# A change to a kernel

A Trainium2 kernel in Tile. Each change is traced through the code before it is run; then its result is given, and at the end why.

## The inputs

From the reference program:

~~~python
D_MODEL = 1024
BATCH = 1
SEQ = 256
DEPTH = 1
CHUNK = 64
Q_BLOCK = 128
MEM_LEN = 256
EPS = 1e-6
DA_HEADS = 4
DA_QK_DIM = D_MODEL // 16
DA_V_DIM = 2 * DA_QK_DIM
DA_QK_COLS = DA_HEADS * 2 * DA_QK_DIM
DA_WIDTH = DA_HEADS * DA_V_DIM
GLA_HEADS = 4
GLA_K_DIM = D_MODEL // 16
GLA_V_DIM = D_MODEL // 8
GLA_QK_COLS = GLA_HEADS * GLA_K_DIM
GLA_WIDTH = GLA_HEADS * GLA_V_DIM
GLA_GATE_RANK = 16
GLA_TAU = 16.0
MIX_WIDTH = DA_WIDTH + GLA_WIDTH
IN_WIDTH = 2 * DA_QK_COLS + DA_WIDTH + 2 * GLA_QK_COLS + 2 * GLA_WIDTH + GLA_GATE_RANK
CROSS_HEADS = 4
CROSS_DIM = D_MODEL // CROSS_HEADS
N_GROUPS = 4
EXPERTS_PER_GROUP = 8
N_EXPERTS = N_GROUPS * EXPERTS_PER_GROUP
TOP_K = 2
D_EXPERT = D_MODEL // 2
EXPERT_BLOCK = 128
HEAD_DIM = 64
MOBA_HEADS = 8
MOBA_BLOCK = 256
MOBA_TOPK = 3
MOBA_Q_CHUNK = 8
DSA_HEADS = 8
DSA_TOPK = 256
DSA_Q_CHUNK = 16
IDX_HEADS = 8
IDX_DIM = 64
X_HEADS = 4
X_HEAD_DIM = 128
ROPE_THETA = 10000.0
RMS_EPS = 1e-6
N_BRANCH = 3
NEG_INF = -jnp.inf
def setup_inputs(seed=0):
    out = dict(first_inputs(seed))
    for name, value in second_inputs(seed + 1).items():
        if name != "x":
            out[name + "_2"] = value
    return out
def setup_inputs(seed=0):
    import zlib
    import numpy as np
    out = dict(_drawn_inputs(seed))
    spreads = {}
    factors = {'da_q_norm': 3.73,
     'lambda_k2': 5.096,
     'da_out_norm': 2.812,
     'gla_gate_b': 3.104,
     'gla_out_norm': 3.799,
     'norm_cross': 8.0,
     'norm_mem': 8.0,
     'cross_q_norm': 8.0,
     'cross_k_norm': 6.621,
     'b_group': 8.0,
     'b_expert': 4.527,
     'g_in_2': 7.54,
     'b_merge_2': 8.0,
     'g_mem_2': 8.0,
     'g_final_2': 2.67}
    for name, (base, spread) in spreads.items():
        noise = np.random.default_rng([zlib.crc32(name.encode()), seed]).standard_normal(out[name].shape)
        drawn = base * np.exp(spread * noise) if base else spread * noise
        out[name] = __import__('jax').numpy.asarray(drawn.astype(out[name].dtype))
    for name, factor in factors.items():
        out[name] = (out[name] * factor).astype(out[name].dtype)
    return out
~~~

## The kernel

This version passes the check below. Parts that the changes do not touch are left out, as marked.

~~~python
from contextlib import ExitStack
import numpy as np
import concourse.bass as bass
import concourse.tile as tile
from concourse import mybir
from concourse._compat import with_exitstack
F32 = mybir.dt.float32
F32R = mybir.dt.float32r
BF = mybir.dt.bfloat16
I32 = mybir.dt.int32
U8 = mybir.dt.uint8
OP = mybir.AluOpType
AF = mybir.ActivationFunctionType
AX = mybir.AxisListType
P = 128
T = 256
D = 1024
PSUM = bass.MemoryType.PSUM
NEG = -1e30
LAM_INIT = 0.8 - 0.6
PRIO = 400
MEM2_AT = (2, 3, 4)
# ... lines 23 to 30 stand in the diff
    c, m = np.zeros((P, NCST), np.float32), np.zeros((P, NMX), np.float32)
    i = np.arange(P)
    c[:, C_ID:C_ID + P] = np.eye(P, dtype=np.float32)
    same = (i[:, None] // 64) == (i[None, :] // 64)
    L = (same & (i[:, None] <= i[None, :])).astype(np.float32)
    mid = L[:, (i // 64) * 64 + 31]
    end = L[:, (i // 64) * 64 + 63]
    m[:, M_TRI:M_TRI + 128] = (L - mid) / 16
    m[:, M_TRI + 128:M_TRI + 256] = L / 16
    m[:, M_TRI + 256:M_TRI + 384] = (end - L) / 16
# ... lines 41 to 46 stand in the diff
    for tc in range(2):
        ang = (i + 128 * tc).astype(np.float32)[:, None] * inv[None].astype(np.float32)
        cos, sin = np.cos(ang), np.sin(ang)
        c[:, C_COS + 64 * tc:C_COS + 64 * tc + 64] = np.concatenate([cos, cos], 1)
        c[:, C_SIN + 64 * tc:C_SIN + 64 * tc + 64] = np.concatenate([sin, -sin], 1)
    m[:64, M_PAIR] = 1
    m[64:, M_PAIR + 1] = 1
    c[:, C_ROW] = i
# ... lines 55 to 58 left out
def tile_layers(ctx: ExitStack, tc: tile.TileContext, A, out, dbg=None, upto=99):
    nc = tc.nc
    V, S, PE, G, SP = nc.vector, nc.scalar, nc.tensor, nc.gpsimd, nc.sync
    R1, R2, R3, UT, K2A, K2B = 5, 2, 2, 7, 27, 31
    REUSE = dict(reuse_waits="tile")
    const = ctx.enter_context(tc.tile_pool(name="const", bufs=1))
    small = ctx.enter_context(tc.tile_pool(name="small", bufs=4))
    ring1 = ctx.enter_context(tc.tile_pool(name="ring1", bufs=1))
    utp = ctx.enter_context(tc.tile_pool(name="utp", bufs=1))
    wspf = ctx.enter_context(tc.tile_pool(name="wspf", bufs=1))
    kvp = ctx.enter_context(tc.tile_pool(name="kvp", bufs=1))
    pmm = ctx.enter_context(tc.tile_pool(name="pmm", bufs=4, space=PSUM))
    psm = ctx.enter_context(tc.tile_pool(name="psm", bufs=4, space=PSUM))
    st = {"ring2": None, "ring3": None, "n": 0, "floor": 10 ** 9}
    ORDER = ["u"] * 5 + ["1"] * R1 + ["u"] * (UT - 5) + ["2"] * R2 + ["3"] * R3
    def unit(dt=F32):
        if st["ring2"] is None:
# ... lines 76 to 81 stand in the diff
            return ring1.tile([P, 2048], dt, tag="w1", name="w1", bufs=R1)
        if r == "2":
            return st["ring2"].tile([P, 2048], dt, tag="w2", name="w2", bufs=R2)
        return st["ring3"].tile([P, 2048], dt, tag="w3", name="w3", bufs=R3)
# ... lines 86 to 89 left out
    def tiny(n, dt=F32):
        return small.tile([P, n], dt, tag=f"t{n}", name=f"t{n}", bufs=8)
    def k2(shape=(P, 512), dt=F32):
        return st["k2"].tile(list(shape), dt, tag="k2", name="k2")
    def ut(shape=(P, 2048), dt=F32, name="ut"):
        return utp.tile(list(shape), dt, tag="ut", name=name, bufs=UT)
# ... lines 96 to 98 left out
        if dbg is not None and name in dbg:
            SP.dma_start(dbg[name], ap)
    def open_layer(n, k2n, wn):
        st["k2"] = tc.alloc_tile_pool(name="k2" + n, bufs=k2n, **REUSE)
        st["wsp"] = tc.alloc_tile_pool(name="wsp" + n, bufs=wn, **REUSE)
# ... lines 104 to 108 left out
    cst = const.tile([P, NCST], F32, name="cst")
    for tt in range(2):
        SP.dma_start(h[:, tt], A["x"][tt * P:(tt + 1) * P])
    S.dma_start(vec_r, A["vecs"])
    S.dma_start(cst[:, :P], A["cst"][:, :P])
    mx = tc.alloc_tile_pool(name="mx", bufs=1, **REUSE)
# ... lines 115 to 117 left out
    gwx = mx.tile([17, 256], F32, name="gwx")
    lamv = mx.tile([P, 4, 64], F32, name="lamv")
    ident = cst[:, C_ID:C_ID + P]
# ... lines 121 to 126 stand in the diff
    PE.transpose(vps[:, :NVEC], vec_r, ident[:NVEC, :NVEC])
    V.tensor_copy(vec, vps[:, :NVEC])
    hb = const.tile([P, 26], F32, name="hb")
    V.tensor_scalar(hb[:, :24], vec[:, V_MERGE:V_MERGE + 24], 0.5, None, op0=OP.mult)
# ... lines 131 to 152 stand in the diff
        for tt in range(2):
            hs = h[:, tt, blk * 512:(blk + 1) * 512]
            V.tensor_tensor(hs, ps[tt], hs, op=OP.add)
# ... lines 156 to 170 stand in the diff
            S.activation(hi, ps, AF.Copy)
            V.tensor_tensor(lo, ps, hi.bitcast(F32), op=OP.subtract)
        else:
            S.activation(hi, ps, AF.Copy, scale=g)
            V.scalar_tensor_tensor(lo, ps, g, hi.bitcast(F32), op0=OP.mult, op1=OP.subtract)
    def ut_pair():
        return ut((P, 8, T), F32R, "uh"), ut((P, 8, T), F32R, "ul")
    def feature_major(xn, v0, pair=None):
        uh, ul = pair or ut_pair()
        for q in range(4):
            ps = smp((P, 2, T))
            for tt in range(2):
                for dd in range(2):
                    d = 2 * q + dd
                    PE.transpose(ps[:, dd, tt * P:(tt + 1) * P], xn[:, tt, d * P:(d + 1) * P], ident)
            for dd in range(2):
                d = 2 * q + dd
                evac_split(uh[:, d], ul[:, d], ps[:, dd], col(v0 + d))
# ... lines 189 to 195 stand in the diff
        us = []
        for k in range(k0, k0 + nd, 4):
            u = unit()
            v = u[:, :4 * n].rearrange("p (d n) -> p d n", d=4)
            SP.dma_start(v, W[k * P:(k + 4) * P, c0:c0 + n].rearrange("(d p) n -> p d n", p=P))
            us.append(v)
        return us
    def w_split(src, fill):
        d, n = src.shape[1:]
        if fill:
            wh = wspf.tile([P, d * n], F32R, tag="whf", name="whf", bufs=2)
            wl = wspf.tile([P, d * n], F32R, tag="wlf", name="wlf", bufs=2)
        else:
            wh = st["wsp"].tile([P, d * n], F32R, tag="whm", name="whm")
            wl = st["wsp"].tile([P, d * n], F32R, tag="wlm", name="wlm")
        wh = wh.rearrange("p (d n) -> p d n", d=d)
        wl = wl.rearrange("p (d n) -> p d n", d=d)
        with tc.high_priority(offset=0 if fill else max(0, min(PRIO, tc.cur_priority - st["floor"]))):
            S.activation(wh, src, AF.Copy)
            V.tensor_tensor(wl, src, wh.bitcast(F32), op=OP.subtract)
        return wh, wl
    def gemm(uT, W, c0, n, form, fill=0, nd=8, ps=None, k0=0, part=None):
        uh, ul = uT
        lo, cnt = part or (0, nd)
        nf = n // P if form == "B" else 0
        if ps is None:
            ps = [mmp((P, 2, T)) for _ in range(nf // 2)] if form == "B" else [mmp() for _ in range(2)]
        us = w_units(W, c0, n, lo, cnt, fill)
        step = 1 if fill else 2
        for k in range(0, cnt, step):
            wh, wl = w_split(us[k // 4][:, k % 4:k % 4 + step], fill)
            ds_ = [lo + k + dd for dd in range(step)]
            if form == "A":
                for tt in range(2):
                    for dd, d in enumerate(ds_):
                        o, sl = ps[tt][:, :n], slice(tt * P, (tt + 1) * P)
                        PE.matmul(o, uh[:, d, sl], wh[:, dd], start=d == 0, stop=False)
                        PE.matmul(o, uh[:, d, sl], wl[:, dd], start=False, stop=False)
                        PE.matmul(o, ul[:, d, sl], wh[:, dd], start=False, stop=d == nd - 1)
            else:
                for dd, d in enumerate(ds_):
                    for f in range(nf):
                        o, sl = ps[f // 2][:, f % 2], slice(f * P, (f + 1) * P)
                        PE.matmul(o, wh[:, dd, sl], uh[:, d], start=d == 0 and f % 2 == 0, stop=False,
                                  skip_group_check=True)
                        PE.matmul(o, wh[:, dd, sl], ul[:, d], start=False, stop=False, skip_group_check=True)
                        PE.matmul(o, wl[:, dd, sl], uh[:, d], start=False, stop=d == nd - 1, skip_group_check=True)
        return ps
    def gemm_res(uT, W):
        ps = [None, None]
        for half in range(2):
            for blk in range(2):
                ps[blk] = gemm(uT, W, blk * 512, 512, "A", ps=ps[blk], part=(4 * half, 4))
# ... lines 249 to 255 stand in the diff
    S.dma_start(wgr, A["w_gr"])
    S.dma_start(gwx, A["gwx"])
    S.dma_start(cstm, A["cstm"])
    S.dma_start(lamv, bass.AP(tensor=A["lam"].tensor, offset=A["lam"].offset, ap=[[0, P], [64, 4], [1, 64]]))
    S.dma_start(cst[:, P:], A["cst"][:, P:])
    msk = mx.tile([P, 256], U8, name="msk")
    G.tensor_copy(msk, cstm[:, M_MSK:M_MSK + 256])
    wgh, wgl = w_split(wgr.rearrange("p (d n) -> p d n", d=8), 1)
# ... lines 264 to 272 left out
    for tt in range(2):
# ... lines 274 to 277 left out
    S.activation(az, az, AF.Exp, scale=-1.0)
    S.activation(az, az, AF.Ln, bias=1.0)
    la = k2((P, 2, 256))
    V.scalar_tensor_tensor(la, z, 0.0, az, op0=OP.min, op1=OP.subtract)
# ... lines 282 to 287 left out
        V.tensor_scalar(dqT[f], dqps[f], col(V_DAQ), None, op0=OP.mult)
# ... lines 289 to 294 left out
    V.tensor_scalar(sc_q, rq, 0.125, None, op0=OP.mult)
# ... lines 296 to 299 left out
    for tt in range(2):
# ... lines 301 to 304 left out
    for tt in range(2):
        V.tensor_tensor(kn_[tt], dkps[tt].rearrange("p (a b) -> p a b", a=8),
                        rk[:, 8 * tt:8 * tt + 8, None].to_broadcast([P, 8, 64]), op=OP.mult)
    Ex = ut((P, 4, 2, T), name="Ex")
    for tt in range(2):
        for f in range(2):
            ps = smp((P, 3, P))
            PE.matmul(ps, la[:, tt, f * P:(f + 1) * P], tri, start=True, stop=True)
            S.activation(Ex[:, :3, f, tt * P:(tt + 1) * P], ps, AF.Exp)
            S.activation(Ex[:, 3, f, tt * P:(tt + 1) * P], ps[:, 0], AF.Exp, scale=-1.0)
    e_pos, e_run, e_end, e_neg = Ex[:, 0], Ex[:, 1], Ex[:, 2], Ex[:, 3]
    qps = gemm(u1, W_IN, 1536, 512, "B")
    memx = ut((P, 2, D), name="memx")
    for tt in range(2):
        SP.dma_start(memx[:, tt], A["mem"][tt * P:(tt + 1) * P])
# ... lines 320 to 326 stand in the diff
    def mem_gemm(i, part=(0, 8)):
        mem_ps[i] = gemm(mT, A["w_ckv"], i * 512, 512, "A", fill=1, ps=mem_ps.get(i), part=part)
    def mem_keys(blk):
        ps = mem_ps[blk]
        ss4 = tiny(4)
        for tt in range(2):
            for hh in range(2):
                S.activation(junk_a[:, :256], ps[tt][:, hh * 256:(hh + 1) * 256], AF.Square,
                             accum_out=ss4[:, 2 * tt + hh:2 * tt + hh + 1])
        rk = rsqrt(ss4, 1.0 / 256, 4)
        kn_ = [k2() for _ in range(2)]
        for tt in range(2):
# ... lines 339 to 341 left out
        for hh in range(2):
            pt = smp((P, 2, T))
            for tt in range(2):
                for cc in range(2):
                    PE.transpose(pt[:, cc, tt * P:(tt + 1) * P], kn_[tt][:, hh * 256 + cc * P:hh * 256 + (cc + 1) * P],
                                 ident)
            for cc in range(2):
                S.activation(kT[2 * blk + hh][:, cc], pt[:, cc], AF.Copy, scale=col(V_CK + cc))
    def mem_values(blk):
        ps = mem_ps[2 + blk]
        for tt in range(2):
            vv[tt][blk] = k2()
            S.activation(vv[tt][blk], ps[tt], AF.Copy)
    dkT = []
    for tt in range(2):
        ps = smp((P, 4, P))
        for hd in range(4):
            PE.transpose(ps[:, hd], kn_[tt][:, 2 * hd:2 * hd + 2].rearrange("p a b -> p (a b)"), ident)
        x = k2((P, 4, P))
        S.activation(x, ps, AF.Copy, scale=col(V_DAK))
        dkT.append(x)
    lt = mx.tile([P, 64], F32, name="lt")
    ld = tiny(2)
    for j in range(2):
        V.tensor_tensor_reduce(lt, lamv[:, 2 * j], lamv[:, 2 * j + 1], 1.0, 0.0, OP.mult, OP.add, ld[:, j:j + 1])
# ... lines 367 to 370 left out
    pTd, r8s, smt = [], [], []
    def diff_scores(tt):
# ... lines 373 to 394 left out
        for hd in range(4):
            for s in range(2):
                j = 2 * hd + s
                S.activation(sm[hd][s], sm[hd][s], AF.Exp, bias=nb[:, j:j + 1],
                             scale=sc_q[:, 8 * tt + j:8 * tt + j + 1], accum_out=s8[:, j:j + 1])
# ... lines 400 to 404 left out
        for hd in range(4):
# ... lines 406 to 422 left out
        V.scalar_tensor_tensor(o, qps[0], 0.125, e, op0=OP.mult, op1=OP.mult)
    for o, e in ((kn, e_neg), (kp, e_pos), (kd, e_end)):
        V.tensor_tensor(o, qps[1], e, op=OP.mult)
    gv = [k2() for _ in range(2)]
    vps2 = gemm(u1, W_IN, 2048, 512, "A")
    for tt in range(2):
# ... lines 429 to 431 left out
    for tt in range(2):
# ... lines 433 to 444 left out
    for tt in range(2):
        ps = smp((P, 2, P))
# ... lines 447 to 452 left out
    for tt in range(2):
# ... lines 454 to 456 left out
    for c in range(3):
        rs_ = slice(64 * (c % 2), 64 * (c % 2) + 64)
        ps = smp((P, 2, P))
# ... lines 460 to 466 left out
        else:
            for hp in range(2):
                V.scalar_tensor_tensor(s[:, hp], state[c][:, hp], e_run[:, hp, c * 64 + 63:c * 64 + 64], ps[:, hp],
                                       op0=OP.mult, op1=OP.add)
        state.append(s)
    gps2 = gemm(u1, W_IN, 2560, 512, "A")
    mem_gemm(0, (0, 4))
    og = []
    ss8 = tiny(8)
    for tt in range(2):
        o = k2((P, 4, P))
        pss = [smp((P, 2, P)) for _ in range(2)]
        for hp in range(2):
# ... lines 480 to 482 left out
            for cc in range(2):
                c = 2 * tt + cc
                for r in range(2) if c else ():
                    rs_ = slice(64 * r, 64 * r + 64)
# ... lines 487 to 490 left out
        for hd in range(4):
            S.activation(junk_a[:, :P], o[:, hd], AF.Square, accum_out=ss8[:, 4 * tt + hd:4 * tt + hd + 1])
        og.append(o)
    rso = rsqrt(ss8, 1.0 / 128, 8)
    dump("og0", og[0])
# ... lines 496 to 514 stand in the diff
    ch = cl = None
    def cat(b, src, g, tt):
        ps = smp((P, 4, P))
        for hd in range(4):
            PE.transpose(ps[:, hd], src[:, hd], ident)
        sl = (slice(None), slice(4 * b, 4 * b + 4), slice(tt * P, (tt + 1) * P))
        evac_split(ch[sl], cl[sl], ps, g)
    ch, cl = ut_pair()
    for tt in range(2):
        cat(0, da[tt], hb[:, 24:25], tt)
    for tt in range(2):
        t = k2()
        S.activation(t, gps2[tt], AF.Tanh, scale=0.5)
        V.scalar_tensor_tensor(t, t, 1.0, gps2[tt], op0=OP.add, op1=OP.mult)
        for hd in range(4):
            V.scalar_tensor_tensor(og[tt][:, hd], og[tt][:, hd], rso[:, 4 * tt + hd:4 * tt + hd + 1],
                                   t[:, hd * P:(hd + 1) * P], op0=OP.mult, op1=OP.mult)
    mem_keys(0)
    for tt in range(2):
        cat(1, og[tt], hb[:, 25:26], tt)
    gemm_res((ch, cl), A["w_o"])
    dump("h1", h)
    mem_gemm(1, (0, 4))
    xn = norm_rows()
    mem_gemm(1, (4, 4))
    uc = feature_major(xn, V_CROSS)
    mem_keys(1)
    qT = [k2((P, 2, T)) for _ in range(4)]
    rq_ps = smp((P, 2, 4))
    for blk in range(2):
        ps = gemm(uc, A["w_cq"], blk * 512, 512, "B")
        for f in range(2):
            hd = 2 * blk + f
            sq = k2((P, 2, T))
            S.activation(sq, ps[f], AF.Square)
            for cc in range(2):
                V.tensor_scalar(qT[hd][:, cc], ps[f][:, cc], col(V_CQ + cc), None, op0=OP.mult)
            for tt in range(2):
                for cc in range(2):
                    PE.matmul(rq_ps[:, tt, hd:hd + 1], sq[:, cc, tt * P:(tt + 1) * P], ones[:, :1],
                              start=cc == 0, stop=cc == 1)
    rq = rsqrt(rq_ps.rearrange("p a b -> p (a b)"), 1.0 / 256, 8)
    sc_q, ns_q = tiny(8), tiny(8)
    V.tensor_scalar(sc_q, rq, 1.0 / 16, None, op0=OP.mult)
    V.tensor_scalar(ns_q, rq, -1.0 / 16, None, op0=OP.mult)
    mem_gemm(2)
    mem_values(0)
    pt_in = [[None] * 2 for _ in range(4)]
    for hp in range(2):
        for tt in range(2):
            m2, s2, nb, r2 = tiny(2), tiny(2), tiny(2), tiny(2)
# ... lines 566 to 573 left out
            for hh in range(2):
                j = 2 * hp + hh
                S.activation(e[:, hh], ps[:, hh], AF.Exp, bias=nb[:, hh:hh + 1],
                             scale=sc_q[:, 4 * tt + j:4 * tt + j + 1], accum_out=s2[:, hh:hh + 1])
# ... lines 578 to 584 left out
    for hd in range(4):
        ps = smp((P, 2, T))
        for tt in range(2):
            for mt in range(2):
                PE.transpose(ps[:, mt, tt * P:(tt + 1) * P], pt_in[hd][tt][:, mt * P:(mt + 1) * P], ident)
        p = k2((P, 2, T))
        S.activation(p, ps, AF.Copy)
        ps = smp((P, 2, T))
        for dc in range(2):
            c0 = (hd % 2) * 256 + dc * P
            for mt in range(2):
                PE.matmul(ps[:, dc], vv[mt][hd // 2][:, c0:c0 + P], p[:, mt], start=mt == 0, stop=mt == 1)
        evac_split(oh[:, 2 * hd:2 * hd + 2], ol[:, 2 * hd:2 * hd + 2], ps)
    gemm_res((oh, ol), A["w_co"])
    dump("h2", h)
    close_layer()
    mx.release()
    if upto <= 2:
        return
    xkT = [kv().rearrange("p (a b) -> p a b", a=2) for _ in range(2)]
    xv = [kv() for _ in range(2)]
    moeb = tc.alloc_tile_pool(name="moeb", bufs=1, **REUSE)
    st["ring2"] = tc.alloc_tile_pool(name="ring2", bufs=1, **REUSE)
    rt = tc.alloc_tile_pool(name="rt", bufs=1, **REUSE)
    def mt(shape, name, dt=F32):
        return moeb.tile([P] + list(shape), dt, name=name)
    def bc(ap, n):
        return ap[:, :, None].to_broadcast([P, 2, n])
    wrt = mt([288], "wrt")
# ... lines 614 to 620 stand in the diff
            ps = smp((P, 2, T))
            for tt in range(2):
                for dd in range(2):
                    d = 2 * q + dd
                    PE.transpose(ps[:, dd, tt * P:(tt + 1) * P], xn[:, tt, d * P:(d + 1) * P], ident)
            S.activation(xfT[:, 2 * q], ps[:, 0], AF.Copy, scale=col(V_FFN + 2 * q))
# ... lines 627 to 669 stand in the diff
            ps = smp((P, 4, P))
            for dd in range(4):
                d = 4 * q4 + dd
                for tt in range(2):
                    PE.matmul(ps[:, dd], xn[:, tt, d * P:(d + 1) * P], Dm[:, tt].rearrange("p e s -> p (e s)"),
                              start=tt == 0, stop=tt == 1)
            for dd in range(4):
                d = 4 * q4 + dd
                if dd % 2:
                    S.activation(xg[:, d], ps[:, dd], AF.Copy, scale=col(V_FFN + d))
                else:
                    V.tensor_scalar(xg[:, d], ps[:, dd], col(V_FFN + d), None, op0=OP.mult)
# ... lines 682 to 703 stand in the diff
        PE.matmul(cps[:32, 0:1], M[:, tt], ones[:, :1], start=tt == 0, stop=tt == 1)
    flag = moeb.tile([32, 1], F32, name="flag")
    V.tensor_scalar(flag, cps[:32, 0:1], 32.5, None, op0=OP.is_gt)
    cps = smp((P, 64))
    PE.matmul(cps[:32, 0:1], U[:32, :32], flag, start=True, stop=True)
    ohr = moeb.tile([32, 32], F32, name="ohr")
    V.tensor_scalar(ohr, iota[:32], cps[:32, 0:1], flag, op0=OP.is_equal, op1=OP.mult)
    cps = smp((P, 64))
    PE.matmul(cps[:1, :32], cst[:32, C_ROW:C_ROW + 1], ohr, start=True, stop=True)
    PE.matmul(cps[:1, 32:33], flag, ones[:32, :1], start=True, stop=True)
    lst = moeb.tile([1, 33], I32, name="lst")
# ... lines 715 to 722 left out
        loads.extend([lambda j=j: go(j) for j in range(4)])
    def add_dn(q, k, fine):
        W = A["w_e_down"]
# ... lines 726 to 729 left out
        def go_fine():
            us = [unit().rearrange("p (c n) -> p c n", c=2) for _ in range(4)]
# ... lines 732 to 737 left out
        loads.extend([go_fine] if fine else [lambda j=j: go(j) for j in range(4)])
# ... lines 739 to 743 left out
    def fetch(n):
        while len(loaded) < n:
            loaded.extend(loads.pop(0)())
    def weights(n):
        st["i"] += n
        fetch(st["i"])
        return loaded[st["i"] - n:st["i"]]
    st["i"] = 0
    fetch(R1 + R2 + UT)
    def silu_mul(o, gp, up, t):
# ... lines 754 to 764 stand in the diff
                    for j in range(4):
                        PE.matmul(ps[32 * j:32 * j + 32], xg[:, d, 32 * j:32 * j + 32], us[j][:, dd, g],
                                  start=d == 0, stop=d == 7, tile_position=(0, 32 * j))
        t = wspf.tile([P, 512], F32, tag="whf", name="mt", bufs=2)
        silu_mul(t, gp, up, t)
        ps = smp((P, 4, P))
        for c in range(4):
            PE.transpose(ps[:, c], t[:, c * P:(c + 1) * P], ident)
        hT = moeb.tile([P, 4, P], F32, tag="hT", name="hT", bufs=2)
        S.activation(hT, ps, AF.Copy)
        V.tensor_tensor(Dm, Dm, gate[:, :, 4 * q:4 * q + 4, None].to_broadcast([P, 2, 4, 32]), op=OP.mult)
        ps = smp((P, 2, P))
        for tt in range(2):
# ... lines 778 to 781 left out
        for k in range(2):
            us = weights(4)
# ... lines 784 to 789 left out
        o = moeb.tile([P, D], F32, tag="eo", name="eo", bufs=1)
# ... lines 791 to 804 left out
    def overflow():
        n_over = nc.values_load(lst[0:1, 32:33], min_val=0, max_val=15)
        with tc.For_i(0, n_over, 1) as i:
            e = nc.values_load(lst[0:1, bass.ds(i, 1)], min_val=0, max_val=31)
            xfT = rows_T()
            gc = mt([2], "gc")
            V.tensor_copy(gc, over[:, :, bass.ds(e, 1)].rearrange("p a b -> p (a b)"))
            pss = [[mmp((P, 2, T)) for _ in range(2)] for _ in range(2)]
            for g, W in enumerate((A["w_e_gate"], A["w_e_up"])):
                for k in range(4):
                    u = rt.tile([P, 2, 512], F32, tag="ow", name="ow", bufs=2)
                    SP.dma_start(u, W[bass.ds(e, 1), 2 * k * P:2 * (k + 1) * P, :].rearrange("o (d p) n -> p (o d) n", p=P))
                    for dd in range(2):
                        d = 2 * k + dd
                        for c in range(4):
                            PE.matmul(pss[g][c // 2][:, c % 2], u[:, dd, c * P:(c + 1) * P], xfT[:, d],
                                      start=d == 0 and c % 2 == 0, stop=d == 7, skip_group_check=True)
            hd_ = moeb.tile([P, 4, T], F32, tag="eo", name="eo", bufs=1)
            for f in range(2):
                x = hd_[:, 2 * f:2 * f + 2]
                silu_mul(x, pss[0][f], pss[1][f], x)
            dn = [[mmp() for _ in range(2)] for _ in range(2)]
            for c in range(4):
                u = rt.tile([P, 2, 512], F32, tag="ow", name="ow", bufs=2)
                SP.dma_start(u, A["w_e_down"][bass.ds(e, 1), c * P:(c + 1) * P, :].rearrange("o p (b n) -> p (o b) n", b=2))
                for tt in range(2):
                    for b in range(2):
                        PE.matmul(dn[tt][b], hd_[:, c, tt * P:(tt + 1) * P], u[:, b], start=c == 0, stop=c == 3)
            for tt in range(2):
                for b in range(2):
                    hs = h[:, tt, b * 512:(b + 1) * 512]
                    V.scalar_tensor_tensor(hs, dn[tt][b], gc[:, tt:tt + 1], hs, op0=OP.mult, op1=OP.add)
    m2 = {}
    def mem2_in():
        src = m2["x"] = unit().rearrange("p (a b) -> p a b", a=2)
        for tt in range(2):
            SP.dma_start(src[:, tt], A["mem_2"][tt * P:(tt + 1) * P])
    ejunk = lambda: moeb.tile([P, D], BF, tag="eo", name="eo", bufs=1)
# ... lines 843 to 849 stand in the diff
            S.activation(xkT[f], ps[f], AF.Copy)
    def mem2_v():
# ... lines 852 to 864 stand in the diff
        if q == MEM2_AT[0] - 1:
            mem2_in()
    dump("h3", h)
    for k in ("ring3", "ring2"):
        st[k].release()
    st["ring2"] = None
    moeb.release()
    if upto <= 3:
# ... lines 873 to 876 left out
    def rope(o, ps, tt):
        n = ps.shape[1]
        cos = cst[:, None, C_COS + 64 * tt:C_COS + 64 * tt + 64].to_broadcast([P, n, 64])
        sin = cst[:, None, C_SIN + 64 * tt:C_SIN + 64 * tt + 64].to_broadcast([P, n, 64])
        a, b = k2((P, n, 64)), k2((P, n, 64))
        V.tensor_tensor(a, ps, cos, op=OP.mult)
        V.tensor_tensor(b, ps, sin, op=OP.mult)
# ... lines 884 to 888 left out
        ps = gemm(u2, W2, c0, 512, "A")
        r = []
        for tt in range(2):
# ... lines 892 to 906 left out
    for tt in range(2):
# ... lines 908 to 920 left out
    for tt in range(2):
# ... lines 922 to 940 left out
        V.tensor_tensor(acc, acc, caus, op=OP.add)
        for _ in range(8):
# ... lines 943 to 947 left out
        V.tensor_tensor(mk, mk, caus, op=OP.min)
        dmask.append(mk)
    def gate_T(c0):
        ps = gemm(u2, W2, c0, 512, "B")
# ... lines 952 to 967 left out
    class Chunks:
        def __init__(self, ts):
            self.ts = ts
# ... lines 971 to 973 left out
    def attend(qT, kT, v, masks):
        pT = [[None] * 2 for _ in range(2)]
        for tt in range(2):
# ... lines 977 to 980 left out
            for p0 in range(0, 4, n):
# ... lines 982 to 988 left out
                for r in range(2):
                    x = k2((P, n, nk))
                    for p in range(n):
# ... lines 992 to 994 left out
                        S.activation(x[:, p], x[:, p], AF.Exp, bias=nb[:, hd:hd + 1], scale=0.125,
                                     accum_out=s8[:, hd:hd + 1])
# ... lines 997 to 1022 left out
        ps = gemm(u2, W2, c0, 512, "A")
        r = []
        for tt in range(2):
# ... lines 1026 to 1030 left out
    def branch(i, y, W, blk, first):
# ... lines 1032 to 1040 left out
        for f in range(2):
            sl = slice(4 * blk + 2 * f, 4 * blk + 2 * f + 2)
# ... lines 1043 to 1059 left out
    ps = gemm(u2, W2, 4680, 512, "B")
# ... lines 1061 to 1065 left out
    for tt in range(2):
        m4, s4, nb, r4 = tiny(4), tiny(4), tiny(4), tiny(4)
# ... lines 1068 to 1084 left out
    for hd in range(4):
        ps = smp((P, 2, T))
        for tt in range(2):
# ... lines 1088 to 1098 left out
    for blk in range(2):
        branch(0, ym, A["w_up_moba_2"], blk, True)
        branch(1, yd, A["w_up_dsa_2"], blk, False)
        branch(2, yx, A["w_up_cross_2"], blk, False)
    uu = ut_pair()
    for q in range(4):
        sl = slice(2 * q, 2 * q + 2)
        S.activation(uu[0][:, sl], uacc[:, sl], AF.Copy, scale=0.5)
        V.scalar_tensor_tensor(uu[1][:, sl], uacc[:, sl], 0.5, uu[0][:, sl].bitcast(F32), op0=OP.mult, op1=OP.subtract)
    gemm_res(uu, A["w_out_2"])
# ... lines 1109 to 1115 stand in the diff
    S.activation(h[:, 1], h[:, 1], AF.Copy, scale=rs[:, 1:2])
    for tt in range(2):
        SP.dma_start(out[tt * P:(tt + 1) * P], h[:, tt])
    close_layer()
def pack(inputs):
    f = {k: np.asarray(v) for k, v in inputs.items()}
    c, m = shape_constants()
    row = lambda *n: [f[k].reshape(-1) for k in n]
    vecs = np.concatenate(row("norm_mix", "norm_cross", "norm_mem", "norm_ffn", "g_in_2", "g_mem_2", "b_merge_2",
# ... lines 1125 to 1144 left out
def kernel(**inputs):
# ... lines 1146 to 1149 left out
    A = {k: nc.dram_tensor(k, arrays[k].shape, mybir.dt.from_np(arrays[k].dtype), kind="ExternalInput").ap()
# ... lines 1151 to 1156 left out
~~~

## The check

Each version is built for the chip and then run in the instruction-level simulator with its race detector on. The run must end, and the outputs must be finite and agree with the reference within bounds. A version can fail by a data race, a semaphore race, a deadlock, NaN or inf, wrong values, a read of memory that it has not written, or a refusal by the build. The simulator fills memory that was never written with NaN and refuses most reads of bytes that still belong to an earlier tile. Tile gives a tile its slot at its first write; tiles of one tag take their slots in the order in which the code first writes them, while other ready work may be reordered; a deadlock over slots is found when the kernel is built.

## Change 1, to the kernel above

~~~diff
--- before.py
+++ after.py
@@ -23,8 +23,8 @@
 V_MIX, V_CROSS, V_MEM, V_FFN, V_IN2, V_MEM2, V_MERGE = 0, 8, 16, 24, 32, 40, 48
 V_DAQ, V_DAK, V_DAO, V_GLAO, V_CQ, V_CK = 72, 73, 74, 75, 76, 78
 NVEC = 80
-C_ID, C_U, C_IOTA, C_ROW, C_ONE, C_COS, C_SIN, C_CAUS = 0, 128, 256, 288, 289, 417, 545, 673
-NCST = 929
+C_ID, C_U, C_IOTA, C_ROW, C_ONE, C_COS, C_SIN, C_CAUS = 0, 128, 256, 320, 321, 449, 577, 705
+NCST = 961
 M_TRI, M_BLK, M_MSK, M_PAIR = 0, 384, 640, 896
 NMX = 898
 def shape_constants():
@@ -41,6 +41,7 @@
     m[:, M_BLK + 128:M_BLK + 256] = np.where((i[None, :] // 64) <= (i[:, None] // 64), 0, NEG)
     c[:, C_CAUS + 128:C_CAUS + 256] = np.where(i[None, :] <= i[:, None], 0, NEG)
     c[:, C_IOTA:C_IOTA + 32] = np.arange(32, dtype=np.float32)
+    c[:, C_IOTA + 32:C_IOTA + 64] = np.arange(1, 33, dtype=np.float32)
     c[:, C_U:C_U + P] = i[:, None] < i[None, :]
     c[:, C_ONE:C_ONE + P] = 1
     inv = np.power(np.float32(10000.0), -np.arange(32, dtype=np.float32) * np.float32(2.0) / np.float32(64))
@@ -76,6 +77,8 @@
             return ring1.tile([P, 2048], dt, tag="w1", name="w1", bufs=R1)
         r = ORDER[st["n"] % len(ORDER)]
         st["n"] += 1
+        if r == "3" and st["ring3"] is None:
+            return unit(dt)
         if r == "u":
             return ut((P, 2048), dt)
         if r == "1":
@@ -121,6 +124,7 @@
     tri = cstm[:, M_TRI:M_TRI + 384]
     ones = cst[:, C_ONE:C_ONE + P]
     iota = cst[:, C_IOTA:C_IOTA + 32]
+    iota1 = cst[:, C_IOTA + 32:C_IOTA + 64]
     U = cst[:, C_U:C_U + P]
     vec = const.tile([P, NVEC], F32, name="vec")
     vps = smp()
@@ -131,22 +135,37 @@
     V.tensor_scalar(hb[:, 24:25], vec[:, V_DAO:V_DAO + 1], 1.0 - LAM_INIT, None, op0=OP.mult)
     V.tensor_scalar(hb[:, 25:26], vec[:, V_GLAO:V_GLAO + 1], 0.5, None, op0=OP.mult)
     junk_a = const.tile([P, 512], BF, name="junk_a")
+    vecn = const.tile([P, 48], F32, name="vecn")
+    V.tensor_scalar(vecn, vec[:, :48], -1.0 / 8192, None, op0=OP.mult)
     def col(i):
-        return vec[:, i:i + 1]
+        return vecn[:, i:i + 1] if i < 48 else vec[:, i:i + 1]
     def rsqrt(ss, mul, n, eps=1e-6):
         x, y, q = tiny(n), tiny(n), tiny(n)
         V.tensor_scalar(x, ss, mul, eps, op0=OP.mult, op1=OP.add)
+        G.tensor_scalar(y.bitcast(I32), x.bitcast(I32), -0.5, float(0x5f3759df), op0=OP.mult, op1=OP.add)
+        for _ in range(3):
+            G.tensor_tensor(q, y, y, op=OP.mult)
+            G.tensor_tensor(q, q, x, op=OP.mult)
+            G.tensor_scalar(q, q, -0.5, 1.5, op0=OP.mult, op1=OP.add)
+            G.tensor_tensor(y, q, y, op=OP.mult)
+        return y
+    def rsqrt2(x):
+        y, q = tiny(2), tiny(2)
         V.tensor_scalar(y.bitcast(I32), x.bitcast(I32), -0.5, float(0x5f3759df), op0=OP.mult, op1=OP.add)
-        for _ in range(3):
-            V.tensor_tensor(q, y, y, op=OP.mult)
-            V.scalar_tensor_tensor(q, q, -0.5, x, op0=OP.mult, op1=OP.mult)
-            V.scalar_tensor_tensor(y, q, 1.5, y, op0=OP.add, op1=OP.mult)
+        for f in (3.0, 12.0, 768.0):
+            for c in range(2):
+                s = slice(c, c + 1)
+                V.scalar_tensor_tensor(q[:, s], y[:, s], y[:, s], x[:, s], op0=OP.mult, op1=OP.mult)
+            for c in range(2):
+                s = slice(c, c + 1)
+                V.scalar_tensor_tensor(y[:, s], q[:, s], f, y[:, s], op0=OP.subtract, op1=OP.mult)
         return y
-    def sumsq(src, junk):
+    def row_rs(src, junk):
         ss = tiny(2)
-        S.activation(junk(), src(0), AF.Square, accum_out=ss[:, 0:1])
-        V.scalar_tensor_tensor(junk(), src(1), 1.0, src(1), op0=OP.mult, op1=OP.mult, accum_out=ss[:, 1:2])
-        return ss
+        S.activation(junk(), src(0), AF.Square, scale=1 / 32, accum_out=ss[:, 0:1])
+        V.scalar_tensor_tensor(junk(), src(1), 1 / 1024, src(1), op0=OP.mult, op1=OP.mult, accum_out=ss[:, 1:2])
+        V.tensor_scalar(ss, ss, 1e-6, None, op0=OP.add)
+        return rsqrt2(ss)
     kjunk = lambda: k2((P, D), BF)
     hss = {}
     def residual(ps, blk):
@@ -156,15 +175,17 @@
         if blk == 0:
             hss["p"] = tiny(4)
         for tt in range(2):
-            S.activation(junk_a[:, :512], h[:, tt, blk * 512:(blk + 1) * 512], AF.Square,
+            S.activation(junk_a[:, :512], h[:, tt, blk * 512:(blk + 1) * 512], AF.Square, scale=1 / 32,
                          accum_out=hss["p"][:, 2 * blk + tt:2 * blk + tt + 1])
-    def h_sumsq():
+    def h_rs():
         ss = tiny(2)
-        V.tensor_tensor(ss, hss["p"][:, 0:2], hss["p"][:, 2:4], op=OP.add)
-        return ss
+        V.scalar_tensor_tensor(ss, hss["p"][:, 0:2], 1e-6, hss["p"][:, 2:4], op0=OP.add, op1=OP.add)
+        return rsqrt2(ss)
     def scaled(xn, src, rs):
-        V.tensor_scalar(xn[:, 0], src(0), rs[:, 0:1], None, op0=OP.mult)
-        S.activation(xn[:, 1], src(1), AF.Copy, scale=rs[:, 1:2])
+        for b in range(2):
+            sl = slice(b * 512, b * 512 + 512)
+            V.tensor_scalar(xn[:, 0, sl], src(0)[:, sl], rs[:, 0:1], None, op0=OP.mult)
+            S.activation(xn[:, 1, sl], src(1)[:, sl], AF.Copy, scale=rs[:, 1:2])
         return xn
     def evac_split(hi, lo, ps, g=None):
         if g is None:
@@ -189,7 +210,7 @@
         return uh, ul
     hsrc = lambda tt: h[:, tt]
     def norm_rows():
-        return scaled(ut((P, 2, D), name="xn"), hsrc, rsqrt(h_sumsq(), 1.0 / D, 2))
+        return scaled(ut((P, 2, D), name="xn"), hsrc, h_rs())
     def norm_h(v0):
         return feature_major(norm_rows(), v0)
     def w_units(W, c0, n, k0, nd, fill):
@@ -249,7 +270,7 @@
         for blk in range(2):
             residual(ps[blk], blk)
     W_IN = A["w_in"]
-    rs = rsqrt(sumsq(hsrc, kjunk), 1.0 / D, 2)
+    rs = row_rs(hsrc, kjunk)
     u1 = feature_major(scaled(ut((P, 2, D), name="xn"), hsrc, rs), V_MIX)
     st["floor"] = tc.cur_priority
     dqps = gemm(u1, W_IN, 0, 512, "B")
@@ -320,7 +341,7 @@
     msrc = lambda tt: memx[:, tt]
     mT = []
     def mem_T():
-        mT.extend(feature_major(scaled(memx, msrc, rsqrt(sumsq(msrc, kjunk), 1.0 / D, 2)), V_MEM))
+        mT.extend(feature_major(scaled(memx, msrc, row_rs(msrc, kjunk)), V_MEM))
     kT = [kv().rearrange("p (a b) -> p a b", a=2) for _ in range(4)]
     vv = [[None] * 2 for _ in range(2)]
     mem_ps = {}
@@ -496,19 +517,23 @@
     dump("og1", og[1])
     diff_pT(1)
     mem_gemm(0, (4, 4))
-    da = []
+    dps4, ss4 = [], tiny(8)
     for tt in range(2):
         ps = smp((P, 4, P))
         for hd in range(4):
             for kt in range(tt + 1):
                 PE.matmul(ps[:, hd], pTd[tt][kt][:, hd], dv[kt][:, hd * P:(hd + 1) * P], start=kt == 0, stop=kt == tt)
-        ss4 = tiny(4)
         for hd in range(4):
-            S.activation(junk_a[:, :P], ps[:, hd], AF.Square, scale=r8s[tt][:, hd, 0:1], accum_out=ss4[:, hd:hd + 1])
-        rs4 = rsqrt(ss4, 1.0 / 128, 4)
-        V.tensor_tensor(rs4, rs4, r8s[tt][:, :, 0], op=OP.mult)
+            S.activation(junk_a[:, :P], ps[:, hd], AF.Square, scale=r8s[tt][:, hd, 0:1],
+                         accum_out=ss4[:, 4 * tt + hd:4 * tt + hd + 1])
+        dps4.append(ps)
+    rs4 = rsqrt(ss4, 1.0 / 128, 8)
+    da = []
+    for tt in range(2):
+        r4 = tiny(4)
+        V.tensor_tensor(r4, rs4[:, 4 * tt:4 * tt + 4], r8s[tt][:, :, 0], op=OP.mult)
         o = k2((P, 4, P))
-        V.tensor_tensor(o, ps, rs4[:, :, None].to_broadcast([P, 4, P]), op=OP.mult)
+        V.tensor_tensor(o, dps4[tt], r4[:, :, None].to_broadcast([P, 4, P]), op=OP.mult)
         da.append(o)
     dump("da0", da[0])
     dump("da1", da[1])
@@ -614,7 +639,7 @@
     brt = mt([36], "brt")
     S.dma_start(wrt, A["w_rt"])
     S.dma_start(brt, bass.AP(tensor=A["b_rt"].tensor, offset=A["b_rt"].offset, ap=[[0, P], [1, 36]]))
-    xn = scaled(mt([2, D], "xn"), hsrc, rsqrt(h_sumsq(), 1.0 / D, 2))
+    xn = scaled(mt([2, D], "xn"), hsrc, h_rs())
     def rows_T():
         xfT = rt.tile([P, 8, T], F32, tag="xfT", name="xfT")
         for q in range(4):
@@ -627,43 +652,43 @@
             V.tensor_scalar(xfT[:, 2 * q + 1], ps[:, 1], col(V_FFN + 2 * q + 1), None, op0=OP.mult)
         return xfT
     xfT = rows_T()
-    lg = mt([2, 36], "lg")
+    lg = mt([2, 40], "lg")
+    G.memset(lg[:, :, 4:8], -3e38)
+    vals, vale = mt([2, 8], "vals"), mt([2, 8], "vale")
+    G.memset(vals, 3e38)
+    G.memset(vale, 3e38)
     lps = smp((P, 2, 36))
     for tt in range(2):
         for d in range(8):
             PE.matmul(lps[:, tt], xfT[:, d, tt * P:(tt + 1) * P], wrt[:, d * 36:(d + 1) * 36], start=d == 0, stop=d == 7)
-    V.tensor_tensor(lg, lps, brt[:, None, :].to_broadcast([P, 2, 36]), op=OP.add)
-    def first_max(src, n, name):
-        m, iv, i1 = mt([2], name + "m"), mt([2, n], name + "v"), mt([2], name + "i")
-        V.tensor_reduce(m, src, axis=AX.X, op=OP.max)
-        V.tensor_tensor(iv, src, bc(m, n), op=OP.is_equal)
-        V.scalar_tensor_tensor(iv, iv, -1024.0, iota[:, None, :n].to_broadcast([P, 2, n]), op0=OP.mult, op1=OP.add)
-        V.tensor_reduce(i1, iv, axis=AX.X, op=OP.min)
-        V.tensor_tensor(iv, iv, bc(i1, n), op=OP.is_equal)
-        return iv, m
-    ohg, gm = first_max(lg[:, :, :4], 4, "g")
-    pen, mle = mt([2, 4], "pen"), mt([2, 32], "mle")
-    V.tensor_scalar(pen, ohg, -NEG, NEG, op0=OP.mult, op1=OP.add)
-    V.tensor_tensor(mle.rearrange("p a (g e) -> p a g e", g=4), lg[:, :, 4:].rearrange("p a (g e) -> p a g e", g=4),
-                    pen[:, :, :, None].to_broadcast([P, 2, 4, 8]), op=OP.add)
-    oh1, m1 = first_max(mle, 32, "a")
-    ml2_ = mt([2, 32], "ml2")
-    V.scalar_tensor_tensor(ml2_, oh1, 3 * NEG, mle, op0=OP.mult, op1=OP.add)
-    oh2, m2 = first_max(ml2_, 32, "b")
+    V.tensor_tensor(lg[:, :, :4], lps[:, :, :4], brt[:, None, :4].to_broadcast([P, 2, 4]), op=OP.add)
+    V.tensor_tensor(lg[:, :, 8:], lps[:, :, 4:], brt[:, None, 4:].to_broadcast([P, 2, 32]), op=OP.add)
+    pen, mle, ml2 = mt([2, 8], "pen"), mt([2, 32], "mle"), mt([2, 32], "ml2")
+    V.tensor_reduce(vals[:, :, 0:1], lg[:, :, :4], axis=AX.X, op=OP.max)
+    for tt in range(2):
+        V.match_replace(pen[:, tt], vals[:, tt], lg[:, tt, :8], 1e37)
+    V.tensor_scalar(pen, pen, 1e36, NEG, op0=OP.is_lt, op1=OP.mult)
+    V.tensor_tensor(mle.rearrange("p a (g e) -> p a g e", g=4), lg[:, :, 8:].rearrange("p a (g e) -> p a g e", g=4),
+                    pen[:, :, :4, None].to_broadcast([P, 2, 4, 8]), op=OP.add)
+    top = mt([2, 8], "top")
+    for tt in range(2):
+        V.max(top[:, tt], mle[:, tt])
+    V.tensor_copy(vale[:, :, :2], top[:, :, :2])
+    for tt in range(2):
+        V.match_replace(ml2[:, tt], vale[:, tt], mle[:, tt], 1e37)
     M = mt([2, 32], "M")
-    V.tensor_tensor(M, oh1, oh2, op=OP.add)
+    V.tensor_scalar(M, ml2, 1e36, None, op0=OP.is_gt)
     pps = smp((P, 2, 32))
     PE.matmul(pps[:, 0], U, M[:, 0], start=True, stop=True)
     PE.matmul(pps[:, 1], ones, M[:, 0], start=True, stop=False)
     PE.matmul(pps[:, 1], U, M[:, 1], start=False, stop=True)
     pos, over = mt([2, 32], "pos"), mt([2, 32], "over")
     V.scalar_tensor_tensor(pos, pps, 1.0, M, op0=OP.add, op1=OP.mult)
-    V.tensor_scalar(pos, pos, -1.0, None, op0=OP.add)
     sel = {}
     def gather(q):
         Dm = moeb.tile([P, 2, 4, 32], F32, tag="Dm", name="Dm", bufs=2)
         for tt in range(2):
-            V.tensor_tensor(Dm[:, tt], iota[:, None, :].to_broadcast([P, 4, 32]),
+            V.tensor_tensor(Dm[:, tt], iota1[:, None, :].to_broadcast([P, 4, 32]),
                             pos[:, tt, 4 * q:4 * q + 4, None].to_broadcast([P, 4, 32]), op=OP.is_equal)
         xg = moeb.tile([P, 8, P], F32, tag="xg", name="xg", bufs=2)
         for q4 in range(2):
@@ -682,22 +707,18 @@
         sel[q] = (Dm, xg)
     gather(0)
     eg, se, pg = mt([2, 4], "eg"), mt([2], "se"), mt([2], "pg")
-    V.tensor_tensor(eg, lg[:, :, :4], bc(gm, 4), op=OP.subtract)
+    V.tensor_tensor(eg, lg[:, :, :4], vals[:, :, 0:1].to_broadcast([P, 2, 4]), op=OP.subtract)
     S.activation(eg, eg, AF.Exp)
     V.tensor_reduce(se, eg, axis=AX.X, op=OP.add)
-    V.reciprocal(pg, se)
-    e2, den, g1, g2 = mt([2], "e2"), mt([2], "den"), mt([2], "g1"), mt([2], "g2")
-    V.tensor_tensor(e2, m2, m1, op=OP.subtract)
-    S.activation(e2, e2, AF.Exp)
-    V.tensor_scalar(den, e2, 1.0, None, op0=OP.add)
-    V.reciprocal(g1, den)
-    V.tensor_tensor(g1, g1, pg, op=OP.mult)
-    V.tensor_tensor(g2, g1, e2, op=OP.mult)
-    gate, t32 = mt([2, 32], "gate"), mt([2, 32], "t32")
-    V.tensor_tensor(t32, oh1, bc(g1, 32), op=OP.mult)
-    V.tensor_tensor(gate, oh2, bc(g2, 32), op=OP.mult)
-    V.tensor_tensor(gate, gate, t32, op=OP.add)
-    V.tensor_scalar(over, pos, 31.5, None, op0=OP.is_gt)
+    gate, den = mt([2, 32], "gate"), mt([2], "den")
+    V.tensor_tensor(gate, mle, vale[:, :, 0:1].to_broadcast([P, 2, 32]), op=OP.subtract)
+    S.activation(gate, gate, AF.Exp)
+    V.tensor_tensor(gate, gate, M, op=OP.mult)
+    V.tensor_reduce(den, gate, axis=AX.X, op=OP.add)
+    V.tensor_tensor(den, den, se, op=OP.mult)
+    V.reciprocal(pg, den)
+    V.tensor_tensor(gate, gate, bc(pg, 32), op=OP.mult)
+    V.tensor_scalar(over, pos, 32.5, None, op0=OP.is_gt)
     V.tensor_tensor(over, over, gate, op=OP.mult)
     cps = smp((P, 64))
     for tt in range(2):
@@ -754,11 +775,14 @@
         S.activation(t, gp, AF.Tanh, scale=0.5)
         V.scalar_tensor_tensor(t, t, 1.0, gp, op0=OP.add, op1=OP.mult)
         V.scalar_tensor_tensor(o, t, 0.5, up, op0=OP.mult, op1=OP.mult)
-    def experts(q):
+    def experts(q, after=()):
         Dm, xg = sel[q]
         gp, up = mmp(), mmp()
         for k in range(4):
             us = weights(4)
+            if k == 1:
+                for f in after:
+                    f()
             for dd in range(2):
                 d = 2 * k + dd
                 for g, ps in enumerate((gp, up)):
@@ -843,7 +867,7 @@
     def mem2_T():
         src = lambda tt: m2["x"][:, tt]
         pair = [unit(F32R).rearrange("p (d t) -> p d t", d=8) for _ in range(2)]
-        m2["T"] = feature_major(scaled(m2["x"], src, rsqrt(sumsq(src, ejunk), 1.0 / D, 2)), V_MEM2, pair)
+        m2["T"] = feature_major(scaled(m2["x"], src, row_rs(src, ejunk)), V_MEM2, pair)
     def mem2_k():
         ps = gemm(m2["T"], A["w_mem_kv_2"], 0, 512, "B", fill=2)
         for f in range(2):
@@ -852,13 +876,13 @@
         ps = gemm(m2["T"], A["w_mem_kv_2"], 512, 512, "A", fill=2)
         for tt in range(2):
             S.activation(xv[tt], ps[tt], AF.Copy)
-    overflow()
-    rt.release()
-    st["ring3"] = tc.alloc_tile_pool(name="ring3", bufs=1, **REUSE)
     for q in range(8):
-        if q + 1 < 8:
-            gather(q + 1)
-        experts(q)
+        experts(q, [lambda: gather(q + 1)] if q < 7 else [])
+        if q == 0:
+            fetch(st["i"] + R1 + R2 + UT)
+            overflow()
+            rt.release()
+            st["ring3"] = tc.alloc_tile_pool(name="ring3", bufs=1, **REUSE)
         for i, f in enumerate((mem2_T, mem2_k, mem2_v)):
             if q == MEM2_AT[i]:
                 f()
@@ -1109,7 +1133,8 @@
     dump("h4", h)
     gfin = ut((P, 2, D), name="gfin")
     S.dma_start(gfin[:, 0], bass.AP(tensor=A["g_final"].tensor, offset=A["g_final"].offset, ap=[[0, P], [1, D]]))
-    rs = rsqrt(h_sumsq(), 1.0 / D, 2)
+    rs = h_rs()
+    V.tensor_scalar(rs, rs, -1.0 / 8192, None, op0=OP.mult)
     for tt in range(2):
         V.tensor_tensor(h[:, tt], h[:, tt], gfin[:, 0], op=OP.mult)
     V.tensor_scalar(h[:, 0], h[:, 0], rs[:, 0:1], None, op0=OP.mult)
~~~

### Trace

1. Hunks in order.
- Constants: 32 new `cst` columns hold 1..32 (`iota1`); later offsets shift; `NCST` 961.
- `unit`: skips "3" while `ring3` is None.
- `vecn` = vec[:, :48]·(−1/8192); `col` reads it. `rsqrt` moves to GpSimd; new `rsqrt2`, `row_rs` (tag t2).
- `residual` squares with scale 1/32; `h_rs`; `scaled` split in halves; call sites follow.
- Diff-attention norm: both `smp` tiles kept live, one t8 `rsqrt`, new t4 `r4`.
- Router: `lg` [2,40], memsets, `match_replace`, `max`; `pos` becomes 1-based.
- Gates rewritten; `over` threshold 32.5.
- `experts(q, after)` calls `gather(q + 1)` at k == 1; `overflow`, `ring3` move behind `experts(0)`, with a new `fetch` ahead of them.
- Final `rs` scaled by −1/8192.

2. Constants. C_IOTA 256+64 = 320 = C_ROW; C_ONE 321+128 = 449; +128 = 577; +128 = 705; +256 = 961. Consistent. `cst[:, P:]` is loaded by one DMA, which covers `iota1`. `vecn` is written from `vec` before any `col`. Indices 0..47 are exactly the six norm vectors; V_MERGE = 48 and above read `vec`.

3. Is the factor in `rsqrt2` right? Let r = x^−½, y0 ≈ r. A true Newton step gives y1 = y0(3 − x·y0²)/2.
- f = 3: Y1 = (x·y0² − 3)·y0 = −2·y1.
- f = 12: q = 4x·y1², Y2 = (4x·y1² − 12)(−2y1) = 8·y1(3 − x·y1²) = 16·y2.
- f = 768: q = 256x·y2², Y3 = −256·16·(3 − x·y2²)·y2 = −8192·y3.
The −1/8192 in `vecn` cancels it. Every `scaled` result passes through `col(i<48)`: `feature_major`, `rows_T`, and `gather`, where `xg` is a 0/1 selection of `xn`. The final `rs` is corrected explicitly. x is the mean square: (s/32)² summed is Σs²/1024, and the vector form uses 1/1024 directly; eps 1e-6 is added once in both `row_rs` and `h_rs`. `xn` is fp32 and the factor is a power of two, so precision is unchanged. Pointer scalar `y[:, s]` is [P,1], partition 0, fp32.

4. GpSimd `rsqrt`. Is a PSUM operand read? `rq_ps` is read only by `V.tensor_scalar(x, ss, ...)`; GpSimd touches x, y, q in SBUF. The iteration y·(1.5 − 0.5·x·y²) matches the old one. The seed line takes I32 in and out with float immediates. The Trainium skill ("GPSIMD Engine Reference") states that the ordinary elementwise path computes in fp32, the native integer case being a tensor-tensor add, so the seed is bits·(−0.5)+magic rounded in fp32, enough for three iterations. Each Q7 core reads only the partitions it wrote. Whether the builder accepts int32 `tensor_scalar` on GpSimd: the Trainium skill does not say. This stays open as a build risk.

5. Diff-attention slots. `dps4[0]`, `dps4[1]` take two of four `psm` slots and are released by the `V.tensor_tensor(o, dps4[tt], ...)` lines, which need `rs4`, `r4`, and a k2 slot. In t8 (bufs 8), `ss4`, x, y, q are added while `rso` is live until the og scaling; `r8s` comes from lines left out, so the t8 count cannot be completed. Earlier `rsqrt` temporaries release independently. Nothing printed makes `rs4` depend on a later PSUM tile. Indices `4*tt + hd` cover 0..7.

6. Group choice. `lg[:, :, 0:4]`, `[4:8]` (memset) and `[8:40]` are all written. `vals` slots 1..7 are 3e38 and match nothing, as −3e38 pads and logits differ from it. `match_replace(pen, vals, lg[:8], 1e37)` marks the maximum; `is_lt 1e36` times NEG gives 0 there and −1e30 elsewhere, as before. Operand order is (out, values, data, imm) by shape: for `ml2` the out is 32 wide, `vale` 8, `mle` 32, which agrees. All operands are SBUF starting at partition 0.

7. Expert choice. `V.max` gives the top 8 of `mle`, the eight experts of the chosen group; the code takes `[:2]` as the two largest, which relies on descending order. `M` = `ml2 > 1e36` marks two experts. For tokens with `M` = 1, `pos` = count+1; for `M` = 0, `pos` = 0, which matches no entry of `iota1` (1..32). Slot s matches pos = s+1. The 33rd token has pos 33 > 32.5 and goes to `over`, previously 32 > 31.5; `flag` count > 32.5 is in line with both. `ohr` still uses the 0-based `iota`.

8. Gates. gate = exp(mle − max): other groups give exp(−1e30) = 0, which times M = 0 is 0, with no inf or NaN. den = (1+e2)·se ≥ 1, and gate = {1, e2}/den equals the old g1, g2. `vals[:, :, 0:1]` replaces `gm`. The old router name `m2` is gone; `m2 = {}` is defined later regardless.

9. Weight ring. ORDER = u×5, 1×5, u×2, 2×2, 3×2. Per expert block: 16 gate/up units and 8 down units. The first `fetch(14)` loads in fours, so 16 units are requested: n = 0..13, then n = 14, 15 are skipped, then u, u. The passing code also ran this fetch before `ring3` existed; lines left out govern its exact counts, and the skip covers either case. The recursion ends after at most two steps. Units 15 and 16 are ut tiles 8 and 9 of seven slots; they wait on units 1 and 2, released by the k = 0 matmuls, whose four units all hold slots. No cycle.

10. Does the prefetch block `overflow`? After `experts(0)`, st["i"] = 24 and `fetch(38)` loads units 25..40. With a 14-long cycle, unit 25 is position 10. Units 25..38 form one full cycle: 7 u, 5 "1", 2 "2", which fit exactly once earlier users release. Units 39 and 40 are positions 10 and 11, both u, with no free ut slot until `experts(1)` consumes unit 25, which stands after the loop. Since a slot is given at first write and other ready work may be reordered, these two DMAs can be placed after the loop; `overflow` uses `rt`, `moeb`, `pmm` and `psm`, not ut. A cycle arises only if the writes must be completed before the loop block. In the passing code `fetch(14)` likewise over-requests if loads come in fours, but the `add_*` lines are left out, so the grouping is not certain. The constant R1+R2+UT = 14 shows the intent of filling exactly the slots. This remains a possible build-time deadlock.

11. Tiles across the loop. `gather(1)` is traced inside `experts(0)`; `Dm` and `xg` have bufs 2, holding q = 0 and q = 1. For q = 1, `gather(2)` needs the slot of q = 0, whose readers all precede. For q = 7, `after` is empty. The lambda is called within its own trip, so `q` is current. `overflow` reads `xn`, `over`, `lst`, all in `moeb`, still live. Its `eo` tile (bufs 1) waits for the readers of `o` in `experts(0)`, which precede. Its `mmp` tiles, two sets of four, need `pmm` free, and no accumulation stays open between expert blocks in the printed lines. Updates of `h` are additive and ordered by Tile. `ring3` is allocated after `rt.release()` as before.

12. Space. Growth is 128 B in `cst`, 192 B for `vecn`, and the router tiles shrink overall; the total cannot be formed.

13. Weighing. No fault is certain from the printed lines. The arithmetic closes in steps 3, 7 and 8. Possible faults, by order met: a build refusal of the GpSimd int32 instruction (step 4), a slot deadlock from the prefetch before the dynamic loop (step 10), wrong routing should `max` order differ (step 7). The riskiest new access is `fetch(st["i"] + R1 + R2 + UT)` ahead of `overflow()`; it is closed by `if r == "3" and st["ring3"] is None: return unit(dt)` together with the 14-slot cycle, with any excess deferred. The forecast is a pass.

Verdict before the run: it passes the check (chance of passing: 66 in 100).

### Result

The version deadlocked.

~~~text
DeadlockException: Deadlock detected!
Tile Dm_4004 (needed by I-4005, InstTensorTensor from kernel.py::691) is waiting for a slot of tag 'Dm' (without tag= or offset=, a tile's tag is its name) of pool 'moeb' (bufs=2); all of that tag's slots are held by Dm_3351, Dm_3641.
Tile w2_3721 (needed by I-3722, InstDMACopy from kernel.py::742) is waiting for a slot of tag 'w2' (without tag= or offset=, a tile's tag is its name) of pool 'ring2' (bufs=2); all of that tag's slots are held by w2_3536, w2_3718.
Tile w3_3762 (needed by I-3763, InstDMACopy from kernel.py::749) is waiting for a slot of tag 'w3' (without tag= or offset=, a tile's tag is its name) of pool 'ring3' (bufs=2); all of that tag's slots are held by w3_3537, w3_3724.
Tile ut_3970 (needed by I-3971, InstDMACopy from kernel.py::742) is waiting for a slot of tag 'ut' (without tag= or offset=, a tile's tag is its name) of pool 'utp' (bufs=7); all of that tag's slots are held by ut_3715, ut_3764, ut_3766, ut_3768, ut_3786, ut_3788, ut_3967.
Tile w1_4078 (needed by I-4079, InstDMACopy from kernel.py::742) is waiting for a slot of tag 'w1' (without tag= or offset=, a tile's tag is its name) of pool 'ring1' (bufs=5); all of that tag's slots are held by w1_3790, w1_3792, w1_3828, w1_3830, w1_3964.
If the tiles on a line above must be live at the same time, raise bufs= for their tag or give some of them another tag.
  line 1178, in kernel: with tile.TileContext(nc) as tc:
~~~

## Trying a fix

`w2_3721` lacks a slot: `w2_3536` and `w2_3718` hold both. Counting `unit()` calls places `w2_3536` and `w3_3537` as the pair of `mem2_T`, held until `mem2_v` after `experts(4)`. `ut_3715`, `w2_3718`, `w2_3721`, `w3_3724` are the k == 3 group of `experts(3)`; its matmuls need both w2 tiles together, with one slot free. The new `return unit(dt)` discards positions 14 and 15 twice before ring3 exists, adding four to `st["n"]`. The pair should start at 72 + 1 = 73, positions 9 and 10 (w1, ut); it starts at 77, positions 13 and 14. `Dm_4004` and the other waits follow. A repair can restore the phase; resetting `st["n"]` to the loaded count at ring3's creation keeps prefetch and skip. One unit per load is likely.

~~~diff
--- before.py
+++ after.py
@@ -884,4 +884,5 @@
             rt.release()
             st["ring3"] = tc.alloc_tile_pool(name="ring3", bufs=1, **REUSE)
+            st["n"] = len(loaded)
         for i, f in enumerate((mem2_T, mem2_k, mem2_v)):
             if q == MEM2_AT[i]:
~~~

After 38 loads the counter becomes 38, position 6, instead of 42. The last prefetched units sat on w1; four more w1 units follow, and each waits for a unit five w1 places back, always in an earlier group. From there the phase equals the passing kernel's: memory rows on ut, pair on w1 and ut. The remaining risks are the GpSimd integer seed, values or races that the deadlock hid, and a `loaded` count other than 38. A pass is the likelier outcome. Chance of passing: 79 in 100.

The patched version passed the check.

The run bears out that restoring the phase cures the fault, and the patch keeps the prefetch and the skip; the patched version was not run on a chip. The one-unit-per-load guess fits the pass but rests on left-out lines. It gives up the continued rotation: four more units fall on `w1` right after the prefetch. `pair` still draws from the rotation, so another shift could bring the fault back; a place of its own would be sturdier.

## Why change 1 failed

The rule comes from the code and the message: a tag has `bufs` slots, and a tile holds one until its last reader. While long-lived tiles hold slots of a tag, it also needs room for as many tiles of one group of weights read together as fall on that tag.

Before the change no position was skipped, so `pair` fell on "1" and "u", tags with 5 and 7 slots, and each later group of four still fitted beside it.

On a chip. The build stops while the instructions are being ordered, so no program exists and nothing reaches a chip.

The trace in hindsight. No step visited `mem2_in`, `mem2_T` or `mem2_v` as callers of `unit()`. Step 9 said "the skip covers either case" and step 13 closed the risk with "the 14-slot cycle", assuming every unit is a short-lived weight. The printed `pair = [unit(F32R)... for _ in range(2)]`, `MEM2_AT = (2, 3, 4)` and `R2 = 2` were enough, with 24 units per block: the count had to be carried on to q = 2, and it stopped at unit 40.

Step 9's "loads in fours" and step 10's "units 25..40" are likely false: `loads` receives separate lambdas and `fetch` pops one at a time, giving 14 and 38 (`go` is left out). Unit 25 at position 10 is right.

Of the other suspects, the prefetch before `overflow()` is not the fault by itself: the patched version keeps it and passes. It also keeps the GpSimd int32 instruction of step 4 and the `max` order of step 7, so neither fails the check.

To carry over. When a change shifts the counter of a round-robin allocator over several tags, run the counter on to every later caller, and check for each tag that the long-lived tiles on it, plus the tiles on it that one group needs at once while they live, still fit its `bufs`.
